# Modulated transformer block with attention, gated convolution, gated FFN, final norm

A Trainium2 kernel in Tile, and a series of changes to it. Each change is traced through the code, then its result is given.

The kernel streams 2048-column weight chunks with `fetch`, splits the values that `mm3` multiplies into a high and a low F32R part, and forms each such product with three TensorE matmuls. It first computes the shift and scale vectors of the first norm and the modulated inputs, then keys, values and queries with rotary tables, then attention for eight heads. A 31-tap depthwise convolution runs on VectorE between those steps, driven by `conv`, which draws from the generator `taps`. The merged branches pass through the output projection, a second norm, a gated FFN in three groups of `GROUPS`, and a final norm that writes 512 rows. Tile derives the semaphores from the reads and writes of each tile, and tiles of one tag share a fixed number of slots in SBUF or PSUM.

## The inputs

The reference program's inputs, by name, type and shape:

~~~text
x: float32 [1, 512, 1024]
c: float32 [1, 1024]
ctx: float32 [1, 256, 1024]
c_ctx: float32 [1024]
w_mod: float32 [1, 1024, 6144]
b_mod: float32 [1, 6144]
norm1_g: float32 [1, 1024]
w_in: float32 [1, 1024, 4608]
q_norm_g: float32 [1, 128]
k_norm_g: float32 [1, 128]
w_attn_out: float32 [1, 1024, 1024]
conv_dw_w: float32 [1, 31, 512]
conv_dw_b: float32 [1, 512]
conv_ln_g: float32 [1, 512]
conv_ln_b: float32 [1, 512]
w_conv_out: float32 [1, 512, 1024]
w_out: float32 [1, 1024, 1024]
norm2_g: float32 [1, 1024]
w_up: float32 [1, 1024, 5632]
ffn_dw_w: float32 [1, 3, 2816]
ffn_dw_b: float32 [1, 2816]
w_down: float32 [1, 2816, 1024]
final_g: float32 [1024]
~~~

## The kernel

This version passes the check below.

~~~python
from contextlib import ExitStack, contextmanager
import numpy as np
import concourse.bass as bass
import concourse.tile as tile
from concourse import mybir
from concourse.masks import make_identity
F32 = mybir.dt.float32
F32R = mybir.dt.float32r
AF = mybir.ActivationFunctionType
ALU = mybir.AluOpType
AX = mybir.AxisListType
P = 128
D = 1024
KT = D // P
T = 512
TT = T // P
CTX = 256
NH = 8
HD = 128
CONV = 512
CT = CONV // P
TAPS = 31
FFN = 2816
FT = FFN // P
EPS = 1e-6
GRID_W = 64
THETA = 10000.0
CH = 2048
GROUPS = ((0, 11), (11, 7), (18, 4))
CB = 2 * 512 + 32
FIRST = "m0 x0 r0 m1 w0 a0 r1 m2 w1 r2 a1 b0 m3 r3 a2 b1 a3 b2 b3"
WHOLE = (("sh1", 0), ("sc1", 0), ("sc1", 1))
Q_ORDER = "quqqq|uusfufsfsfsf"
KV_LAG, Q_LAG = 3, 3
KV_TAPS = (3, 4, 4, 3, 3, 2, 2, 1, 3, 2, 0, 2, 0, 0, 1, 1, 2, 1, 0, 0)
HEAD_TAPS = (0, 0, 0, 1, 1, 1, 1, 0)
GATE_TAPS = (6, 8, 4)
EARLY, AHEAD = 48, 6
HEAD_FILL = (2, 4, 5, 4, 5, 4, 4, 4)
PV_FIRST = (3, 4, 5)
LN_AT = (3, 4, 6)
MOD_IN = (0, 5, 6, 9, 11, 11)
MOD_OUT = (1, 6, 7, 10, 12, 12)
V_C, V_CC, V_BMOD, V_N1, V_N2 = 0, 8, 16, 64, 72
V_CW, V_CB, V_LG, V_LB = 80, 204, 208, 212
V_FW, V_FB = 216, 282
NV = 304
def cols(w, lo, hi):
    k = w.shape[0] // P
    return w[:, lo:hi].reshape(k, P, hi - lo).transpose(1, 0, 2).reshape(P, -1)
def krows(w, k0, k1, lo, hi):
    return cols(w[k0 * P : k1 * P], lo, hi)
def layout(inp):
    f = lambda n: np.asarray(inp[n])
    w_mod = f("w_mod")[0]
    w_in = f("w_in")[0]
    perm = np.concatenate([np.arange(0, HD, 2), np.arange(1, HD, 2)])
    nqk = (NH + 2) * HD
    qk = w_in[:, :nqk].reshape(D, NH + 2, HD)[:, :, perm].reshape(D, nqk)
    chunks, at = [], {}
    def put(name, a):
        at[name] = len(chunks)
        if a.shape[1] < CH:
            a = np.concatenate([a, np.zeros((P, CH - a.shape[1]), a.dtype)], 1)
        chunks.append(a)
    two = lambda p, q: np.concatenate([p, q], 1)
    w_up, w_dn = f("w_up")[0], f("w_down")[0]
    w_ao, w_co, w_o = f("w_attn_out")[0], f("w_conv_out")[0], f("w_out")[0]
    for j in range(4):
        put(("sc1", j), cols(w_mod, D + 256 * j, D + 256 * j + 256))
        put(("sh1", j), cols(w_mod, 256 * j, 256 * j + 256))
    for name, o in (("g1", 2 * D), ("sh2", 3 * D), ("sc2", 4 * D), ("g2", 5 * D)):
        for j in range(4):
            put((name, j), krows(w_mod, 4 * (j % 2), 4 * (j % 2) + 4, o + 512 * (j // 2), o + 512 * (j // 2) + 512))
    u0, g0 = 1536, 2560
    blk = lambda w, o, i, n=P: cols(w, o + n * i, o + n * i + n)
    for i in range(CT):
        put(("u", i), two(blk(w_in, u0 + CONV, i), blk(w_in, u0, i)))
    kv = np.concatenate([qk[:, D:], w_in[:, 1280:1536]], 1)
    for h in range(2):
        put(("kv", h), krows(kv, 4 * h, 4 * h + 4, 0, 512))
        put(("q0", h), krows(qk, 4 * h, 4 * h + 4, 0, 512))
        put(("q1", h), krows(qk, 4 * h, 4 * h + 4, 512, 1024))
    for j in range(0, 4, 2):
        put(("ga", j // 2), two(blk(w_in, g0, j), blk(w_in, g0, j + 1)))
        put(("ya", j // 2), two(blk(w_ao, 0, j), blk(w_ao, 0, j + 1)))
    for j in range(4, KT):
        put(("gy", j), two(blk(w_in, g0, j), blk(w_ao, 0, j)))
    gb = [blk(w_in, g0 + D, j) for j in range(KT)]
    yb = [blk(w_co, 0, j) for j in range(KT)]
    for j in range(2):
        put(("gz", j), two(gb[2 * j], gb[2 * j + 1]))
    for j in range(4, KT):
        put(("gz", j - 2), two(gb[j], yb[j - 4]))
    for j in range(4, KT, 2):
        put(("gz", 4 + j // 2), two(yb[j], yb[j + 1]))
    for j in range(2):
        for h in range(2):
            put(("wo", j, h), krows(w_o, 4 * h, 4 * h + 4, 512 * j, 512 * j + 512))
    for i in range(FT):
        put(("f", i), two(blk(w_up, 0, i), blk(w_up, FFN, i)))
    for f0, nf in GROUPS:
        for j in range(2):
            for k in range(f0, f0 + nf, 4):
                put(("wd", k, j), krows(w_dn, k, min(k + 4, f0 + nf), 512 * j, 512 * j + 512))
    wts = np.stack(chunks)
    vc = lambda a: a.reshape(-1, P).T
    cw = f("conv_dw_w")[0].reshape(TAPS, CT, P).transpose(2, 1, 0).reshape(P, CT * TAPS)
    fw = f("ffn_dw_w")[0].reshape(3, FT, P).transpose(2, 1, 0).reshape(P, FT * 3)
    vecs = np.concatenate(
        [
            vc(f("c")[0]), vc(f("c_ctx")), vc(f("b_mod")[0]), vc(f("norm1_g")[0]),
            vc(f("norm2_g")[0]), cw, vc(f("conv_dw_b")[0]), vc(f("conv_ln_g")[0]),
            vc(f("conv_ln_b")[0]), fw, vc(f("ffn_dw_b")[0]),
        ],
        1,
    )
    rows = np.concatenate(
        [f("q_norm_g")[0][perm], f("k_norm_g")[0][perm], f("b_mod")[0][2 * D : 3 * D],
         f("b_mod")[0][5 * D :], f("final_g")]
    )[None, :]
    half = HD // 2
    inv = np.float32(THETA) ** (-np.arange(0, half, 2, dtype=np.float32) / np.float32(half))
    r = np.repeat(np.arange(T // GRID_W, dtype=np.float32), GRID_W)
    col = np.tile(np.arange(GRID_W, dtype=np.float32), T // GRID_W)
    ang = np.concatenate([r[:, None] * inv, col[:, None] * inv], -1).astype(np.float32)
    cs = np.stack([np.cos(ang), np.sin(ang)]).astype(np.float32)
    rope = cs.reshape(2, TT, P, half).transpose(2, 0, 1, 3).reshape(P, 2 * TT * half)
    arrays = {
        "x": f("x")[0], "ctx": f("ctx")[0], "wts": wts, "vecs": vecs, "rows": rows,
        "rope": rope,
    }
    return {k: np.ascontiguousarray(v) for k, v in arrays.items()}, at
def body(tc, x_d, ctx_d, wts_d, vecs_d, rows_d, rope_d, out_d, at):
    nc = tc.nc
    es = ExitStack()
    V, S, G, PE = nc.vector, nc.scalar, nc.gpsimd, nc.tensor
    def pool(name, bufs=1, stack=es, **kw):
        return stack.enter_context(tc.tile_pool(name=name, bufs=bufs, reuse_waits="tile", **kw))
    def psum(name, stack):
        return pool(name, 1, stack, space=bass.MemoryType.PSUM)
    hlp = pool("hlp")
    cst = pool("cst")
    wp = pool("wp")
    slot = [cst.tile([P, 2, T], F32R, name=f"s{i}") for i in range(19)]
    cbuf = [cst.tile([P, CB], F32, name=f"cb{i}") for i in range(CT)]
    def split(src, hi, lo):
        a = S.copy(hi, src)
        b = V.tensor_tensor(lo, src, hi.bitcast(F32), ALU.subtract)
        return a.ins, b.ins
    def fetch(name, n=CH):
        raw = wp.tile([P, CH], F32, tag="raw", name="raw", bufs=3)
        nc.sync.dma_start(raw[:, :n], wts_d[at[name], :, :n])
        return raw
    done = []
    def weights(name, w, n=CH):
        raw = fetch(name, n)
        out = []
        for o in range(0, n, 1024):
            m = min(1024, n - o)
            t = hlp.tile([P, 2, 1024], F32R, tag="hl", name="hl", bufs=4)
            done[:] = split(raw[:, o : o + m], t[:, 0, :m], t[:, 1, :m])
            out.append(t[:, :, :m].rearrange("p a (k c) -> p a k c", c=w))
        return out
    def mm3(out, l, r, start, stop):
        l, r = (a if isinstance(a, tuple) else (a[:, 0], a[:, 1]) for a in (l, r))
        out, r = out[:, ::-1], (r[0][:, ::-1], r[1][:, ::-1])
        PE.matmul(out, lhsT=l[0], rhs=r[0], start=start, stop=False)
        PE.matmul(out, lhsT=l[0], rhs=r[1], start=False, stop=False)
        PE.matmul(out, lhsT=l[1], rhs=r[0], start=False, stop=stop)
    def mm_k(o, w, src, n=KT):
        for k in range(n):
            mm3(o, w[:, :, k], src[k], k == 0, k == n - 1)
    tok = lambda t, n=P: slice(t * P, t * P + n)
    flat = lambda t: t.rearrange("p a b -> p (a b)")
    vecs = cst.tile([P, NV], F32, name="vecs")
    nc.sync.dma_start(vecs, vecs_d)
    ident = cst.tile([P, P], F32, name="ident")
    make_identity(nc, ident)
    ones = cst.tile([P, P], F32, name="ones")
    G.memset(ones, 1.0)
    mhalf = cst.tile([P, 4], F32, name="mhalf")
    G.memset(mhalf, -0.5)
    vcol = lambda o, n=1: vecs[:, o : o + n]
    gq = cst.tile([P, 2, HD], F32, name="gq")
    def rsqrt(dst, ss, n, f=1.0):
        V.tensor_scalar(dst, ss, f / n, f * EPS, ALU.mult, ALU.add)
        G.tensor_tensor(dst, dst, mhalf[:, : dst.shape[1]], ALU.pow)
    cs = cst.tile([P, KT, 2], F32, name="cs")
    th = cst.tile([P, 16], F32, name="th")
    S.activation(th, vcol(V_C, 16), AF.Tanh, scale=0.5)
    V.scalar_tensor_tensor(th, th, 1.0, vcol(V_C, 16), ALU.add, ALU.mult)
    V.tensor_scalar(cs, th.rearrange("p (c k) -> p k c", c=2), 0.5, None, ALU.mult)
    bs = cst.tile([P, 16], F32, name="bs")
    V.tensor_scalar(bs[:, 0:8], vcol(V_BMOD + 8, 8), 1.0, None, ALU.add)
    V.tensor_scalar(bs[:, 8:16], vcol(V_BMOD + 32, 8), 1.0, None, ALU.add)
    cwh = vcol(V_CW, CT * TAPS)
    V.tensor_scalar(cwh, cwh, 0.5, None, ALU.mult)
    A1, B1, A1c, B1c, A2, B2 = (cst.tile([P, 8], F32, name=f"m{i}") for i in range(6))
    def small(n, tag):
        return cst.tile([P, n], F32, tag=tag, name=tag, bufs=4)
    def gemv_steps(part, r, k0, c):
        for k in range(r.shape[1]):
            s = cs[:, k0 + k, c : c + 1]
            if k0 + k == 0:
                yield V.tensor_scalar(part, r[:, k], s, None, ALU.mult)
            else:
                yield V.scalar_tensor_tensor(part, r[:, k], s, part, ALU.mult, ALU.add)
    def gemv(*a):
        for _ in gemv_steps(*a):
            pass
    def new_part():
        return cst.tile([P, 512], F32, tag="part", name="part", bufs=2)
    def to_cols(pt, part, n):
        for h in range(n):
            PE.matmul(pt[:, h : h + 1], lhsT=part[:, tok(h)], rhs=ones[:, 0:1], start=True, stop=True)
    def half_row(name, jj):
        part = new_part()
        for h in range(2):
            raw = fetch((name, 2 * jj + h))
            gemv(part, raw.rearrange("p (k c) -> p k c", c=512), 4 * h, 0)
        return part
    sixths = (("g1", 0), ("g1", 1), ("sc2", 0), ("sc2", 1), ("sh2", 0), ("sh2", 1))
    parts = {}
    def mod2(i):
        parts[i] = half_row(*sixths[i])
    def mod2_steps(i):
        n, jj = sixths[i]
        raw = [fetch((n, 2 * jj + h)) for h in range(2)]
        for _ in range(AHEAD):
            yield None
        parts[i] = new_part()
        for h in range(2):
            yield from gemv_steps(parts[i], raw[h].rearrange("p (k c) -> p k c", c=512), 4 * h, 0)
    def gate_row(pt, dst, part, j, f):
        PE.matmul(pt, lhsT=ones, rhs=part, start=True, stop=True)
        d = dst[:, 512 * j : 512 * j + 512]
        V.tensor_tensor(d, pt, d, ALU.add)
        if f != 1.0:
            V.tensor_scalar(d, d, f, None, ALU.mult)
    def normed(xt, xn, junk):
        ss, rs = small(1, "ss"), small(1, "rs")
        S.activation(junk, xt, AF.Square, accum_out=ss)
        rsqrt(rs, ss, D)
        V.tensor_scalar(xn, xt, rs, None, ALU.mult)
    pP = ExitStack()
    hx = slot[0:8]
    kx = slot[8:10]
    kc = [slot[10][:, :, g * CTX : (g + 1) * CTX] for g in range(2)]
    hc = [slot[11 + k // 2][:, :, (k % 2) * CTX : (k % 2) * CTX + CTX] for k in range(KT)]
    qT = slot[15:19] + slot[11:15]
    vs = [(cst.tile([P, HD], F32R, name=f"va{s}"), cst.tile([P, HD], F32, name=f"vb{s}")) for s in range(6)]
    yp = pool("yp")
    y4 = lambda shape, dt=F32: yp.tile(shape, dt, tag="y", name="y", bufs=2)
    p0s = ExitStack()
    ps = psum("ps0", p0s)
    acc = lambda: ps.tile([P, 512], F32, tag="acc", name="acc", bufs=2)
    trp = lambda: ps.tile([P, 512], F32, tag="tr", name="tr", bufs=2)
    bank = lambda: ps.tile([P, 512], F32, tag="bank", name="bank", bufs=4)
    pA = ExitStack()
    tp = pool("tp", stack=pA)
    tmp = lambda: tp.tile([P, T], F32, tag="tmp", name="tmp", bufs=3)
    TABq = tp.tile([P, 2, TT, HD], F32, tag="tabq", name="tabq", bufs=1)
    mark = [None]
    def heads(a):
        return a.rearrange("p (h c) -> p h c", c=HD)
    def head_scale(src, n, f, rs, junk):
        ss = small(4, "ssq")
        for h in range(n):
            S.activation(junk[:, tok(h)], src[:, tok(h)], AF.Square, accum_out=ss[:, h : h + 1])
        rsqrt(rs, ss[:, :n], HD, f)
    def roped(src, n, t, tab, out, b):
        a, b, src = heads(out), heads(b), heads(src)
        V.tensor_tensor(a[:, :n], src[:, :n], tab[:, 0, t : t + 1, :].broadcast_to([P, n, HD]), ALU.mult)
        V.tensor_tensor(b[:, :n], src[:, :n], tab[:, 1, t : t + 1, :].broadcast_to([P, n, HD]), ALU.mult)
        V.tensor_tensor(a[:, :n, 0:64], a[:, :n, 0:64], b[:, :n, 64:128], ALU.subtract)
        mark[0] = V.tensor_tensor(a[:, :n, 64:128], a[:, :n, 64:128], b[:, :n, 0:64], ALU.add).ins
        return a
    qs = cst.tile([P, 2, TT, 4], F32, name="qs")
    def q_norm(src, c, t, out):
        b = tmp()
        head_scale(src, 4, HD, qs[:, c, t], b)
        return roped(src, 4, t, TABq, out, b)
    def q_put(a, c, t):
        pt = trp()
        for h in range(4):
            PE.transpose(pt[:, tok(h)], a[:, h], ident)
        for h in range(4):
            d = qT[4 * c + h][:, :, tok(t)]
            split(pt[:, tok(h)], d[:, 0], d[:, 1])
    def project(o, wq, src, h, t):
        for k in range(4):
            kk = 4 * h + k
            w = wq[k] if len(wq) == 4 else wq[k // 2][:, :, k % 2]
            mm3(o, src[kk][:, :, tok(t)], w, kk == 0, kk == KT - 1)
    with ExitStack() as p0:
        sp = pool("sp", stack=p0)
        kt = lambda: sp.tile([P, 256], F32, tag="kt", name="kt", bufs=8)
        qt = lambda: sp.tile([P, T], F32, tag="qt", name="qt", bufs=4)
        def kv_norm(src, s):
            rs, qn = small(4, "rsq"), kt()
            head_scale(src, 2, 1.0, rs[:, :2], qn)
            for h in range(2):
                S.activation(qn[:, tok(h)], src[:, tok(h)], AF.Copy, scale=rs[:, h : h + 1])
            split(src[:, 256:384], vs[s][0], vlo[:, s])
            S.copy(vs[s][1], src[:, 384:512])
            if s < TT:
                return roped(qn, 2, s, TABk, kt(), qn)
            qn = heads(qn)
            mark[0] = V.tensor_tensor(qn, qn, gq[:, 1:2, :].broadcast_to([P, 2, HD]), ALU.mult).ins
            return qn
        def kv_put(a, s):
            pt = trp()
            for g in range(2):
                PE.transpose(pt[:, tok(g)], a[:, g], ident)
            for g in range(2):
                d = kx[g][:, :, tok(s)] if s < TT else kc[g][:, :, tok(s - TT)]
                split(pt[:, tok(g)], d[:, 0], d[:, 1])
        xt = [cbuf[t][:, 0:D] for t in range(TT)]
        ct = [y4([P, D]) for t in range(2)]
        def modulated(src, k, a, b, dst, n):
            pt = trp()
            for t in range(n):
                PE.transpose(pt[:, tok(t)], src[t][:, tok(k)], ident)
            w = n * P
            h = tmp()
            S.activation(h[:, :w], pt[:, :w], AF.Identity, bias=b[:, k : k + 1], scale=a[:, k : k + 1])
            return split(h[:, :w], dst[:, 0], dst[:, 1])
        cs4 = sp.tile([P, KT, 32], F32, name="cs4")
        G.memset(cs4, 0.0)
        V.tensor_copy(cs4[:, :, 0:2], cs)
        sel = sp.tile([P, 2], F32, name="sel")
        V.tensor_tensor(sel, ident[:, 0:2], ident[:, 32:34], ALU.add)
        for i in (64, 96):
            V.tensor_tensor(sel, sel, ident[:, i : i + 2], ALU.add)
        def mod_rows(name, j):
            r = fetch((name, j)).rearrange("p (k c) -> p k c", c=256)
            pt = acc()
            if (name, j) in WHOLE:
                n = 2
                for k in range(KT):
                    PE.matmul(pt[0:n, 0:256], lhsT=cs[:, k], rhs=r[:, k], start=k == 0, stop=k == KT - 1)
            else:
                n = P
                for k in range(KT):
                    q = 32 * (k % 4)
                    PE.matmul(
                        pt[q : q + 32, 0:256], lhsT=cs4[:, k], rhs=r[:, k], start=k < 4, stop=k >= 4,
                        tile_position=(0, q),
                    )
            row = sp.tile([n, 256], F32, tag="row", name="row", bufs=2)
            V.tensor_copy(row, pt[0:n, 0:256])
            return row, sel if n == P else ident[0:2, 0:2]
        def to_col2(pt, row):
            for h in range(2):
                PE.matmul(pt[:, 2 * h : 2 * h + 2], lhsT=row[0][:, tok(h)], rhs=row[1], start=True, stop=True)
            return pt[:, 0:4].rearrange("p (h c) -> p c h", c=2)
        ub = [[bank(), bank()], [bank(), bank()]]
        wu = {}
        def mod_x(j):
            s = slice(2 * j, 2 * j + 2)
            pt = acc()
            r1 = mod_rows("sh1", j)
            r2 = mod_rows("sc1", j)
            sc = to_col2(pt[:, 4:8], r2)
            for i, a in enumerate((A1, A1c)):
                V.tensor_tensor(a[:, s], sc[:, i], bs[:, s], ALU.add)
                V.tensor_tensor(a[:, s], a[:, s], vcol(V_N1, 8)[:, s], ALU.mult)
            sh = to_col2(pt[:, 0:4], r1)
            for i, b in enumerate((B1, B1c)):
                V.tensor_tensor(b[:, s], sh[:, i], vcol(V_BMOD, 8)[:, s], ALU.add)
        def rows_x(j):
            for k in (2 * j, 2 * j + 1):
                modulated(xt, k, A1, B1, hx[k], TT)
        def u_mm(j, ks):
            for k in ks:
                for i in range(2):
                    mm3(ub[j][i], wu[j][i][:, :, k], hx[k], k == 0, k == KT - 1)
        after = []
        for op in FIRST.split():
            n = int(op[1])
            if op[0] == "x":
                for t in range(TT):
                    nc.sync.dma_start(xt[t], x_d[tok(t), :])
                for t in range(TT):
                    normed(xt[t], xt[t], flat(slot[8 + t]))
            elif op[0] == "m":
                mod_x(n)
            elif op[0] == "r":
                with ExitStack() as q:
                    for i in after:
                        q.enter_context(tc.issue_after(i))
                    rows_x(n)
            elif op[0] == "w":
                wu[n] = weights(("u", n), P)
                after = list(done)
            else:
                u_mm("ab".index(op[0]), (2 * n, 2 * n + 1))
        cin = [b[:, 0 : T + TAPS - 1] for b in cbuf]
        cacc = [b[:, CB - T : CB] for b in cbuf]
        def glu_b(b):
            tb = tmp()
            S.activation(tb, b, AF.Tanh, scale=0.5)
            return tb
        def glu_a(i, tb, a):
            V.scalar_tensor_tensor(cin[i][:, 15 : 15 + T], tb, 1.0, a, ALU.add, ALU.mult)
            G.memset(cin[i][:, 0:15], 0.0)
            G.memset(cin[i][:, 15 + T :], 0.0)
        for i in range(2):
            glu_a(i, glu_b(ub[i][0]), ub[i][1])
        for t in range(2):
            nc.sync.dma_start(ct[t], ctx_d[tok(t), :])
            normed(ct[t], ct[t], flat(slot[8 + t]))
        TABk = sp.tile([P, 2, TT, HD], F32, name="tabk")
        rp = sp.tile([P, T], F32, name="rp")
        nc.sync.dma_start(gq, rows_d[:, 0:256].partition_broadcast(P))
        nc.sync.dma_start(rp, rope_d)
        rp = rp.rearrange("p (a t c) -> p a t c", a=2, t=TT)
        for i, tab in ((1, TABk), (0, TABq)):
            for ab in range(2):
                for h in range(2):
                    s = slice(h * 64, h * 64 + 64)
                    V.tensor_tensor(tab[:, ab, :, s], rp[:, ab], gq[:, i : i + 1, s].broadcast_to([P, TT, 64]), ALU.mult)
        def conv_taps():
            for i in range(CT):
                for j in range(TAPS):
                    w = cwh[:, i * TAPS + j : i * TAPS + j + 1]
                    if j == 0:
                        yield V.tensor_scalar(cacc[i], cin[i][:, 0:T], w, vcol(V_CB + i), ALU.mult, ALU.add)
                    else:
                        yield V.scalar_tensor_tensor(cacc[i], cin[i][:, j : j + T], w, cacc[i], ALU.mult, ALU.add)
        def conv_steps():
            m = None
            for n, op in enumerate(conv_taps()):
                yield op
                if n + 1 == EARLY:
                    m = mod2_steps(0)
                if m:
                    for op in m:
                        if op is None:
                            break
                        yield op
                    else:
                        m = None
        taps = conv_steps()
        def conv(n):
            with tc.issue_after(mark[0]):
                for _ in range(n):
                    next(taps, None)
        kv_taps = iter(KV_TAPS)
        pk = [bank() for t in range(TT)] + [None, None]
        raw = fetch(("kv", 0))
        for k in range(4):
            split(raw[:, 512 * k : 512 * k + 512], qT[k][:, 0], qT[k][:, 1])
        wk = qT[0:4], weights(("kv", 1), 512)
        for t in range(TT):
            project(pk[t], wk[0], hx, 0, t)
            for k in (2 * t, 2 * t + 1):
                mark[0] = modulated(ct, k, A1c, B1c, hc[k], 2)[1]
            conv(next(kv_taps))
        vlo = y4([P, 8, HD], F32R)
        puts, now = [], [0]
        def put(lag, f, *a):
            puts.append((now[0] + lag, f, a))
        def tick():
            now[0] += 1
            while puts and puts[0][0] <= now[0]:
                _, f, a = puts.pop(0)
                f(*a)
        for t in range(TT):
            project(pk[t], wk[1], hx, 1, t)
            tick()
            put(KV_LAG, kv_put, kv_norm(pk[t], t), t)
            conv(next(kv_taps))
        def conv_u(i):
            w = weights(("u", i), P)
            for g in range(2):
                o = acc()
                for k in range(KT):
                    mm3(o, w[g][:, :, k], hx[k], k == 0, k == KT - 1)
                    if k == 3:
                        yield
                if g == 0:
                    tb = glu_b(o)
                else:
                    glu_a(i, tb, o)
                yield
        pk[4:] = [acc(), acc()]
        wq = weights(("q0", 0), 512)
        for t in range(2):
            project(pk[4 + t], wk[0], hc, 0, t)
            tick()
            conv(next(kv_taps))
        for t in range(2):
            project(pk[4 + t], wk[1], hc, 1, t)
            tick()
            put(KV_LAG, kv_put, kv_norm(pk[4 + t], 4 + t), 4 + t)
            conv(next(kv_taps))
        pq = [bank() for t in range(TT)]
        for t in range(TT):
            if t == 1:
                wq1 = weights(("q0", 1), 512)
            project(pq[t], wq, hx, 0, t)
            tick()
            conv(next(kv_taps))
        u = conv_u(2)
        t = 0
        q_in, q_out = Q_ORDER.split("|")
        for op in q_in:
            if op == "q":
                project(pq[t], wq1, hx, 1, t)
                tick()
                put(Q_LAG, q_put, q_norm(pq[t], 0, t, qt()), 0, t)
                conv(next(kv_taps))
                t += 1
            else:
                next(u)
                tick()
        p0s.close()
        ps = psum("ps1", pP)
        two = lambda: ps.tile([P, 2, 512], F32, tag="sc", name="sc", bufs=2)
    with ExitStack() as p1:
        ap_ = pool("ap_", stack=p1)
        pr = {}
        def scores(h, t):
            sc = flat(two())[:, : T + CTX]
            q = qT[h][:, :, tok(t)]
            mm3(sc[:, 0:T], q, kx[h // 4], True, True)
            mm3(sc[:, T : T + CTX], q, kc[h // 4], True, True)
            mx, sm = small(1, "ss"), small(1, "rs")
            V.tensor_reduce(mx, sc, AX.X, ALU.max, negate=True)
            pt = ap_.tile([P, T + CTX], F32, tag="pr", name="pr", bufs=7)
            r = qs[:, h // 4, t, h % 4 : h % 4 + 1]
            V.tensor_tensor(mx, mx, r, ALU.mult)
            S.activation(pt, sc, AF.Exp, bias=mx, scale=r, accum_out=sm)
            mark[0] = V.reciprocal(sm, sm).ins
            S.activation(pt, pt, AF.Copy, scale=sm)
            pr[h, t] = pt
        def fillers():
            wq = weights(("q1", 0), 512) + weights(("q1", 1), 512)
            qa = {}
            for t in range(TT):
                o = acc()
                for k in range(KT):
                    mm3(o, hx[k][:, :, tok(t)], wq[k // 2][:, :, k % 2], k == 0, k == KT - 1)
                    if k == 3:
                        yield
                    if k == 0 and t:
                        q_put(qa[t - 1], 1, t - 1)
                qa[t] = q_norm(o, 1, t, tmp())
                yield
            yield
            q_put(qa[3], 1, 3)
            yield
            yield from conv_u(3)
            for j in range(2):
                yl.append(y4([P, 2, T]))
                for i, w in enumerate(weights(("ga", j), P)):
                    o = acc()
                    for k in range(KT):
                        mm3(o, w[:, :, k], hx[k], k == 0, k == KT - 1)
                        if k == 3:
                            yield
                    S.activation(yl[j][:, i], o, AF.Tanh, scale=0.5)
                    yield
        yl = []
        fill = fillers()
        pv = {}
        t = 0
        for op in q_out:
            if op == "s":
                while any(f is q_put and a[2] == t for _, f, a in puts):
                    tick()
                scores(0, t)
                t += 1
            else:
                next(u if op == "u" else fill)
                tick()
        assert not puts
        vx = lambda s: kx[0][:, :, tok(s)] if s < TT else kc[0][:, :, tok(s - TT)]
        def values(h, s, pT):
            if s == 0:
                pv[h] = acc()
            v = (vs[s][0], vlo[:, s]) if h < 4 else (vx(s)[:, 0], vx(s)[:, 1])
            mm3(pv[h], v, pT, s == 0, s == 5)
            if s == 5:
                split(pv[h], qT[h][:, 0], qT[h][:, 1])
        last = None
        for h in range(NH):
            for s in range(6):
                pt = trp()
                for t in range(TT):
                    PE.transpose(pt[:, tok(t)], pr[h, t][:, tok(s)], ident)
                if h % 4 == s == 0:
                    plo = tp.tile([P, 2, T], F32R, tag="tabq", name="plo", bufs=1) if h else y4([P, 2, T], F32R)
                pT = ap_.tile([P, T], F32R, tag="pT", name="pT", bufs=3), plo[:, s % 2]
                split(pt, *pT)
                if h == 3:
                    split(vs[s][1], vx(s)[:, 0], vx(s)[:, 1])
                if h in PV_FIRST and last is not None:
                    values(*last)
                if s < TT and h + 1 < NH:
                    scores(h + 1, s)
                if h not in PV_FIRST and last is not None:
                    values(*last)
                last = (h, s, pT)
                conv(HEAD_TAPS[h])
                if s >= HEAD_FILL[h]:
                    next(fill, None)
        values(*last)
        for _ in fill:
            pass
    pA.close()
    pP.close()
    attn = qT
    pE = ExitStack()
    p2 = ExitStack()
    ps = psum("ps2", pE)
    acc = lambda: ps.tile([P, 512], F32, tag="acc", name="acc", bufs=8)
    rows = pool("rows", stack=pE)
    g1b = rows.tile([P, D], F32, name="g1b")
    ex = [rows.tile([P, 2, T], F32R, name="ex")]
    bp = pool("bp", stack=p2)
    tmp = lambda: bp.tile([P, T], F32, tag="tmp", name="tmp", bufs=3)
    ya = [yl[j // 2][:, j % 2] for j in range(4)] + [bp.tile([P, T], F32, name=f"ya{j}") for j in range(4)]
    nc.scalar.dma_start(g1b, rows_d[:, 256 : 256 + D].partition_broadcast(P))
    def branch_a(j, w):
        o = acc()
        mm_k(o, w, attn)
        V.scalar_tensor_tensor(ya[j], ya[j], 1.0, o, ALU.add, ALU.mult)
    def mod2_out(i):
        n, jj = sixths[i]
        if n == "g1":
            return gate_row(acc(), g1b, parts[i], jj, 0.5)
        pt = acc()
        to_cols(pt, parts[i], 4)
        d = slice(4 * jj, 4 * jj + 4)
        if n == "sc2":
            V.tensor_tensor(A2[:, d], pt[:, 0:4], bs[:, 8 + 4 * jj : 12 + 4 * jj], ALU.add)
            V.tensor_tensor(A2[:, d], A2[:, d], vcol(V_N2 + 4 * jj, 4), ALU.mult)
        else:
            V.tensor_tensor(B2[:, d], pt[:, 0:4], vcol(V_BMOD + 24 + 4 * jj, 4), ALU.add)
    def mod2_step(n):
        for i in range(6):
            if MOD_OUT[i] == n:
                mod2_out(i)
        for i in range(1, 6):
            if MOD_IN[i] == n:
                mod2(i)
    def chan_sum(tiles):
        s_ = bp.tile([P, T], F32, tag="ln", name="ln", bufs=2)
        V.tensor_tensor(s_, tiles[0], tiles[1], ALU.add)
        V.tensor_tensor(s_, s_, tiles[2], ALU.add)
        V.tensor_tensor(s_, s_, tiles[3], ALU.add)
        return s_
    co = slot[8:11] + ex
    sq = [c[:, 0:T] for c in cin]
    def ln_mean():
        mu = bp.tile([P, T], F32, tag="ln", name="mu", bufs=2)
        o = acc()
        PE.matmul(o, lhsT=ones, rhs=chan_sum(cacc), start=True, stop=True)
        S.activation(mu, o, AF.Copy, scale=1.0 / CONV)
        for i in range(CT):
            V.tensor_tensor(cacc[i], cacc[i], mu, ALU.subtract)
            S.activation(sq[i], cacc[i], AF.Square)
        return chan_sum(sq)
    def ln_var(s_):
        o = acc()
        to_cols(o, s_, TT)
        rc = small(4, "rsq")
        rsqrt(rc, o[:, 0:TT], CONV)
        for t in range(TT):
            V.tensor_scalar(s_[:, tok(t)], ident, rc[:, t : t + 1], None, ALU.mult)
    def ln_out(s_):
        rs = acc()
        PE.matmul(rs, lhsT=ones, rhs=s_, start=True, stop=True)
        for i in range(CT):
            z, tz = cacc[i], sq[i]
            V.tensor_tensor(z, z, rs, ALU.mult)
            S.activation(z, z, AF.Identity, bias=vcol(V_LB + i), scale=vcol(V_LG + i))
            S.activation(tz, z, AF.Tanh, scale=0.5)
            V.scalar_tensor_tensor(z, tz, 1.0, z, ALU.add, ALU.mult)
            S.activation(co[i][:, 0], z, AF.Copy, scale=0.5)
            V.scalar_tensor_tensor(co[i][:, 1], z, 0.5, co[i][:, 0].bitcast(F32), ALU.mult, ALU.subtract)
    M = hx
    gbs = []
    def gate_b(w):
        o = acc()
        mm_k(o, w, hx)
        gb = bp.tile([P, T], F32, tag="gb", name="gb", bufs=5)
        S.activation(gb, o, AF.Tanh, scale=0.5)
        gbs.append(gb)
    def merged(j, w):
        o = acc()
        mm_k(o, w, co, CT)
        t = tmp()
        V.scalar_tensor_tensor(t, gbs[j], 1.0, o, ALU.add, ALU.mult)
        V.tensor_tensor(ya[j], ya[j], t, ALU.add)
    def gy(j):
        wg, wy = weights(("gy", j), P)
        o = acc()
        mm_k(o, wg, hx)
        S.activation(ya[j], o, AF.Tanh, scale=0.5)
        branch_a(j, wy)
    def steps():
        yield
        for j in range(4, 8):
            gy(j)
            yield
        for j in range(2):
            for i, w in enumerate(weights(("ya", j), P)):
                branch_a(2 * j + i, w)
                yield
        for j in range(2):
            for i, w in enumerate(weights(("gz", j), P)):
                gate_b(w)
                yield
    for n, _ in enumerate(steps()):
        if n < LN_AT[0]:
            for _ in range(GATE_TAPS[n]):
                next(taps, None)
        if n == LN_AT[0]:
            for _ in taps:
                pass
            s_ = ln_mean()
        if n == LN_AT[1]:
            ln_var(s_)
        if n == LN_AT[2]:
            ln_out(s_)
        mod2_step(n)
    for j in range(2, 6):
        wg, wy = weights(("gz", j), P, 1536)
        gate_b(wg)
        merged(j - 2, wy)
    for j in range(6, 8):
        w = weights(("gz", j), P, 1024)[0]
        merged(2 * j - 8, w[:, :, 0:4])
        merged(2 * j - 7, w[:, :, 4:8])
    for j in range(KT):
        split(ya[j], M[j][:, 0], M[j][:, 1])
    p2.close()
    fp = pool("fp", stack=pE)
    tmp = lambda: fp.tile([P, T], F32, tag="tmp", name="tmp", bufs=4)
    g2b, fgb = flat(yl[0]), flat(yl[1])
    extra = [fp.tile([P, 2, T], F32R, name=f"e{i}") for i in range(2)]
    x2 = [b[:, 0:D] for b in cbuf]
    for t in range(TT):
        nc.sync.dma_start(x2[t], x_d[tok(t), :])
    ws = slot[11:19] + slot[8:11] + ex
    wo = {}
    for j, h in ((0, 0), (0, 1), (1, 0)):
        raw = fetch(("wo", j, h))
        for k in range(4):
            wo[j, 4 * h + k] = d = ws.pop(0)
            split(raw[:, 512 * k : 512 * k + 512], d[:, 0], d[:, 1])
    for i, w in enumerate(weights(("wo", 1, 1), 512)):
        wo[1, 4 + 2 * i], wo[1, 5 + 2 * i] = w[:, :, 0], w[:, :, 1]
    hx2 = M
    def out_proj(t, j):
        o = acc()
        for k in range(KT):
            mm3(o, M[k][:, :, tok(t)], wo[j, k], k == 0, k == KT - 1)
        m = tmp()
        d = slice(512 * j, 512 * j + 512)
        V.tensor_tensor(m, o, g1b[:, d], ALU.mult)
        V.tensor_tensor(x2[t][:, d], x2[t][:, d], m, ALU.add)
    def norm2(t):
        xn = fp.tile([P, D], F32, tag="xn", name="xn", bufs=2)
        normed(x2[t], xn, xn)
        return xn
    def norm2_t(t, xn):
        for kk in range(2):
            pt = acc()
            for k in range(4):
                PE.transpose(pt[:, tok(k)], xn[:, tok(4 * kk + k)], ident)
            for k in range(4):
                k_ = 4 * kk + k
                h = tmp()
                S.activation(h[:, :P], pt[:, tok(k)], AF.Identity, bias=B2[:, k_ : k_ + 1], scale=A2[:, k_ : k_ + 1])
                d = hx2[k_][:, :, tok(t)]
                split(h[:, :P], d[:, 0], d[:, 1])
    for t, j in ((0, 0), (1, 0), (0, 1), (1, 1)):
        out_proj(t, j)
    xa = norm2(0), norm2(1)
    out_proj(2, 0)
    norm2_t(0, xa[0])
    out_proj(2, 1)
    norm2_t(1, xa[1])
    xa = norm2(2)
    out_proj(3, 0)
    out_proj(3, 1)
    norm2_t(2, xa)
    xa = norm2(3)
    act_free = slot[8:19] + ex + extra
    act = {}
    ap1s = [fp.tile([P, T + 2], F32, name=f"ap{i}") for i in range(2)]
    for t in ap1s:
        G.memset(t[:, 0:1], 0.0)
        G.memset(t[:, T + 1 : T + 2], 0.0)
    nc.scalar.dma_start(fgb, rows_d[:, 256 + 2 * D :].partition_broadcast(P))
    def up_mm(o, w, lo=0, hi=T):
        for k in range(KT):
            mm3(o[:, lo:hi], w[:, :, k], hx2[k][:, :, lo:hi], k == 0, k == KT - 1)
    def up_out(f, a, b):
        ap1 = ap1s[f % 2]
        S.copy(ap1[:, 1 : T + 1], a)
        fw = lambda j: vcol(V_FW + 3 * f + j)
        cv = tmp()
        V.tensor_scalar(cv, ap1[:, 1 : T + 1], fw(1), vcol(V_FB + f), ALU.mult, ALU.add)
        V.scalar_tensor_tensor(cv, ap1[:, 0:T], fw(0), cv, ALU.mult, ALU.add)
        V.scalar_tensor_tensor(cv, ap1[:, 2 : T + 2], fw(2), cv, ALU.mult, ALU.add)
        S.activation(cv, cv, AF.Gelu_apprx_tanh)
        V.tensor_tensor(cv, cv, b, ALU.mult)
        act[f] = d = act_free[f % len(act_free)]
        split(cv, d[:, 0], d[:, 1])
    def up(f):
        wa, wb = weights(("f", f), P)
        a, b = acc(), acc()
        up_mm(a, wa)
        up_mm(b, wb)
        up_out(f, a, b)
    def residual(t, po, lo, hi):
        m = tmp()[:, : hi - lo]
        V.tensor_tensor(m, po, g2b[:, lo:hi], ALU.mult)
        V.tensor_tensor(x2[t][:, lo:hi], x2[t][:, lo:hi], m, ALU.add)
    def down(po, t, f, w, f0, nf):
        mm3(po, act[f][:, :, tok(t)], w, f == f0, f == f0 + nf - 1)
    def last_rows(t, w, f0, nf):
        o = fp.tile([P, D], F32, tag="xn", name="o", bufs=2)
        e, rs = small(4, "rsq")[:, :1], small(1, "rs")
        cuts = (0, 512, 1024) if t < TT - 1 else (0, 512, 768, 1024)
        for lo, hi in zip(cuts, cuts[1:]):
            po = acc()[:, : hi - lo]
            for i in range(nf):
                v = w[lo // 512][i // 2][:, :, i % 2, lo % 512 : lo % 512 + hi - lo]
                down(po, t, f0 + i, v, f0, nf)
            residual(t, po, lo, hi)
            ss = small(1, "ss")
            S.activation(o[:, lo:hi], x2[t][:, lo:hi], AF.Square, accum_out=ss)
            if lo == 0:
                V.tensor_scalar(e, ss, 1.0 / D, EPS, ALU.mult, ALU.add)
            else:
                V.scalar_tensor_tensor(e, ss, 1.0 / D, e, ALU.mult, ALU.add)
        G.tensor_tensor(rs, e, mhalf[:, :1], ALU.pow)
        V.tensor_tensor(x2[t][:, 0:512], x2[t][:, 0:512], fgb[:, 0:512], ALU.mult)
        S.activation(o[:, 0:512], x2[t][:, 0:512], AF.Copy, scale=rs)
        nc.scalar.dma_start(out_d[tok(t), 0:512], o[:, 0:512])
        V.scalar_tensor_tensor(o[:, 512:], x2[t][:, 512:], rs, fgb[:, 512:], ALU.mult, ALU.mult)
        nc.sync.dma_start(out_d[tok(t), 512:], o[:, 512:])
    first = [(weights(("f", f), P), acc(), acc()) for f in range(2)]
    for f, lo in ((0, 0), (1, 0), (0, 256), (1, 256)):
        w, a, b = first[f]
        up_mm(a, w[0], lo, lo + 256)
        up_mm(b, w[1], lo, lo + 256)
        if (f, lo) == (1, 0):
            norm2_t(3, xa)
        if lo:
            up_out(f, a, b)
    nc.scalar.dma_start(g2b, rows_d[:, 256 + D : 256 + 2 * D].partition_broadcast(P))
    for f0, nf in GROUPS:
        for f in range(max(f0, 2), f0 + nf):
            up(f)
            if f in (6, 8):
                part = half_row("g2", (f - 6) // 2)
            if f in (7, 9):
                gate_row(acc(), g2b, part, (f - 7) // 2, 1.0)
        if nf > 4:
            for j in range(2):
                po = [acc() for _ in range(TT)]
                for k in range(f0, f0 + nf, 4):
                    n = min(4, f0 + nf - k)
                    w = weights(("wd", k, j), 512, 512 * n)
                    for t in range(TT):
                        for i in range(n):
                            down(po[t], t, k + i, w[i // 2][:, :, i % 2], f0, nf)
                for t in range(TT):
                    residual(t, po[t], 512 * j, 512 * j + 512)
        else:
            w = [weights(("wd", f0, j), 512, 512 * nf) for j in range(2)]
            for t in range(TT):
                last_rows(t, w, f0, nf)
    pE.close()
    es.close()
def kernel(**inputs):
    import concourse.bacc as bacc
    from concourse.bass_utils import run_bass_kernel_spmd as run
    arrays, at = layout(inputs)
    nc = bacc.Bacc("TRN2", target_bir_lowering=False, num_devices=1)
    d = {
        n: nc.dram_tensor(f"in_{n}", a.shape, F32, kind="ExternalInput").ap()
        for n, a in arrays.items()
    }
    out = nc.dram_tensor("out_0", (T, D), F32, kind="ExternalOutput").ap()
    with tile.TileContext(nc) as tc:
        body(tc, d["x"], d["ctx"], d["wts"], d["vecs"], d["rows"], d["rope"], out, at)
    r = run(nc, [{f"in_{n}": a for n, a in arrays.items()}], core_ids=[0])
    return r.results[0]["out_0"].reshape(1, T, D)
~~~

## The check

Each version is built for the chip and then run in the instruction-level simulator with its race detector on. The run must end, and the outputs must be finite and agree with the reference within bounds. A version can fail by a data race (a PSUM bank conflict among them), a semaphore race, a deadlock, NaN or inf, wrong values, a read of memory that it has not written, or a refusal by the build. The simulator fills memory that was never written with NaN and refuses most reads of bytes that still belong to an earlier tile. Tile gives a tile its slot at its first write; tiles of one tag take their slots in the order in which the code first writes them, while other ready work may be reordered; a deadlock over slots is found when the kernel is built.

## Change 1, to the kernel above

~~~diff
--- before.py
+++ after.py
@@ -164,7 +164,6 @@
         return out
     def mm3(out, l, r, start, stop):
         l, r = (a if isinstance(a, tuple) else (a[:, 0], a[:, 1]) for a in (l, r))
-        out, r = out[:, ::-1], (r[0][:, ::-1], r[1][:, ::-1])
         PE.matmul(out, lhsT=l[0], rhs=r[0], start=start, stop=False)
         PE.matmul(out, lhsT=l[0], rhs=r[1], start=False, stop=False)
         PE.matmul(out, lhsT=l[1], rhs=r[0], start=False, stop=stop)
@@ -885,7 +884,7 @@
     import concourse.bacc as bacc
     from concourse.bass_utils import run_bass_kernel_spmd as run
     arrays, at = layout(inputs)
-    nc = bacc.Bacc("TRN2", target_bir_lowering=False, num_devices=1)
+    nc = bacc.Bacc("TRN2", target_bir_lowering=False, num_devices=1, dynamic_dma_scratch_size=1024)
     d = {
         n: nc.dram_tensor(f"in_{n}", a.shape, F32, kind="ExternalInput").ap()
         for n, a in arrays.items()
~~~

The change removes the column reversal of `out` and `r` in `mm3` and builds the kernel with `dynamic_dma_scratch_size=1024`. Two things are to be checked: whether each output column in `mm3` still pairs with the same column of `r` for every caller, and whether every DMA the kernel issues can work with a scratch area of that size.

Every caller of `mm3` hands over an `out` and an `r` of one width. `mm_k` and `project` use 512 columns. `up_mm` slices both sides with `lo:hi`, the second matmul set of `scores` pairs `sc[:, T : T + CTX]` with the 256 columns of `kc`, and `last_rows` cuts both to `hi - lo`. The deleted line reversed both sides and left `l` alone. Output column c is formed from column c of `r`, so each column keeps its products. The three matmuls still share one `out`, with `start` on the first and `stop` on the third.

Every `dma_start` in the kernel is on `nc.sync` or `nc.scalar`, and the calls written with `G` are only `memset` and `tensor_tensor`. All transfers go from F32 to F32, so none needs a cast. The Trainium skill, "DMA: Bandwidth & Descriptors", says that descriptors for SP and ACT DMAs are made in hardware with no ring in SBUF; the rings belong to DMAs issued from GpSimd. The smaller scratch therefore starves none of these transfers, and leaves the pools more room.

Verdict: it passes the check.

Result: the version passed the check.

## Change 2, on top of change 1

~~~diff
--- before.py
+++ after.py
@@ -73,7 +73,7 @@
         for j in range(4):
             put((name, j), krows(w_mod, 4 * (j % 2), 4 * (j % 2) + 4, o + 512 * (j // 2), o + 512 * (j // 2) + 512))
     u0, g0 = 1536, 2560
-    blk = lambda w, o, i, n=P: cols(w, o + n * i, o + n * i + n)
+    blk = lambda w, o, i, n=P: cols(w, o + n * i, o + n * i + n).reshape(P, -1, n)[:, :, ::-1].reshape(P, -1)
     for i in range(CT):
         put(("u", i), two(blk(w_in, u0 + CONV, i), blk(w_in, u0, i)))
     kv = np.concatenate([qk[:, D:], w_in[:, 1280:1536]], 1)
@@ -144,6 +144,9 @@
     wp = pool("wp")
     slot = [cst.tile([P, 2, T], F32R, name=f"s{i}") for i in range(19)]
     cbuf = [cst.tile([P, CB], F32, name=f"cb{i}") for i in range(CT)]
+    vs = [(cst.tile([P, HD], F32R, name=f"va{s}"), cst.tile([P, HD], F32, name=f"vb{s}")) for s in range(6)]
+    ident, ones = (cst.tile([P, P], F32, name=n) for n in ("ident", "ones"))
+    cst.tile([P, 72], F32, name="gap")
     def split(src, hi, lo):
         a = S.copy(hi, src)
         b = V.tensor_tensor(lo, src, hi.bitcast(F32), ALU.subtract)
@@ -174,9 +177,7 @@
     flat = lambda t: t.rearrange("p a b -> p (a b)")
     vecs = cst.tile([P, NV], F32, name="vecs")
     nc.sync.dma_start(vecs, vecs_d)
-    ident = cst.tile([P, P], F32, name="ident")
     make_identity(nc, ident)
-    ones = cst.tile([P, P], F32, name="ones")
     G.memset(ones, 1.0)
     mhalf = cst.tile([P, 4], F32, name="mhalf")
     G.memset(mhalf, -0.5)
@@ -248,7 +249,6 @@
     kc = [slot[10][:, :, g * CTX : (g + 1) * CTX] for g in range(2)]
     hc = [slot[11 + k // 2][:, :, (k % 2) * CTX : (k % 2) * CTX + CTX] for k in range(KT)]
     qT = slot[15:19] + slot[11:15]
-    vs = [(cst.tile([P, HD], F32R, name=f"va{s}"), cst.tile([P, HD], F32, name=f"vb{s}")) for s in range(6)]
     yp = pool("yp")
     y4 = lambda shape, dt=F32: yp.tile(shape, dt, tag="y", name="y", bufs=2)
     p0s = ExitStack()
@@ -824,28 +824,64 @@
         V.tensor_tensor(x2[t][:, lo:hi], x2[t][:, lo:hi], m, ALU.add)
     def down(po, t, f, w, f0, nf):
         mm3(po, act[f][:, :, tok(t)], w, f == f0, f == f0 + nf - 1)
-    def last_rows(t, w, f0, nf):
-        o = fp.tile([P, D], F32, tag="xn", name="o", bufs=2)
-        e, rs = small(4, "rsq")[:, :1], small(1, "rs")
-        cuts = (0, 512, 1024) if t < TT - 1 else (0, 512, 768, 1024)
-        for lo, hi in zip(cuts, cuts[1:]):
-            po = acc()[:, : hi - lo]
-            for i in range(nf):
-                v = w[lo // 512][i // 2][:, :, i % 2, lo % 512 : lo % 512 + hi - lo]
-                down(po, t, f0 + i, v, f0, nf)
-            residual(t, po, lo, hi)
-            ss = small(1, "ss")
-            S.activation(o[:, lo:hi], x2[t][:, lo:hi], AF.Square, accum_out=ss)
-            if lo == 0:
-                V.tensor_scalar(e, ss, 1.0 / D, EPS, ALU.mult, ALU.add)
-            else:
-                V.scalar_tensor_tensor(e, ss, 1.0 / D, e, ALU.mult, ALU.add)
-        G.tensor_tensor(rs, e, mhalf[:, :1], ALU.pow)
-        V.tensor_tensor(x2[t][:, 0:512], x2[t][:, 0:512], fgb[:, 0:512], ALU.mult)
+    def last_part(t, lo, hi, w, f0, nf):
+        po = acc()[:, : hi - lo]
+        for i in range(nf):
+            v = w[lo // 512][i // 2][:, :, i % 2, lo % 512 : lo % 512 + hi - lo]
+            down(po, t, f0 + i, v, f0, nf)
+        residual(t, po, lo, hi)
+    def last_scale(t, o, rs):
         S.activation(o[:, 0:512], x2[t][:, 0:512], AF.Copy, scale=rs)
         nc.scalar.dma_start(out_d[tok(t), 0:512], o[:, 0:512])
         V.scalar_tensor_tensor(o[:, 512:], x2[t][:, 512:], rs, fgb[:, 512:], ALU.mult, ALU.mult)
         nc.sync.dma_start(out_d[tok(t), 512:], o[:, 512:])
+    def gain(t):
+        V.tensor_tensor(x2[t][:, 0:512], x2[t][:, 0:512], fgb[:, 0:512], ALU.mult)
+    def last_out():
+        return fp.tile([P, D], F32, tag="xn", name="o", bufs=2), small(4, "rsq"), small(4, "ssq")
+    def square(t, lo, hi, o, ss):
+        S.activation(o[:, lo:hi], x2[t][:, lo:hi], AF.Square, accum_out=ss)
+    def mean(e, ss, add):
+        if isinstance(add, float):
+            V.tensor_scalar(e, ss, 1.0 / D, add, ALU.mult, ALU.add)
+        else:
+            V.scalar_tensor_tensor(e, ss, 1.0 / D, add, ALU.mult, ALU.add)
+    def last_rows(t, w, f0, nf):
+        o, e, ss = last_out()
+        for n, (lo, hi) in enumerate(((0, 512), (512, 1024))):
+            last_part(t, lo, hi, w, f0, nf)
+            square(t, lo, hi, o, ss[:, n : n + 1])
+            mean(e[:, n : n + 1], ss[:, n : n + 1], e[:, 0:1] if n else EPS)
+        G.tensor_tensor(e[:, 2:3], e[:, 1:2], mhalf[:, :1], ALU.pow)
+        gain(t)
+        last_scale(t, o, e[:, 2:3])
+    def last_two(w, f0, nf):
+        t, u = TT - 2, TT - 1
+        o, e, ss = last_out()
+        o_, e_, ss_ = last_out()
+        with tc.manual_schedule():
+            last_part(t, 0, 512, w, f0, nf)
+            square(t, 0, 512, o, ss[:, 0:1])
+            last_part(t, 512, 1024, w, f0, nf)
+            mean(e[:, 0:1], ss[:, 0:1], EPS)
+            square(t, 512, 1024, o, ss[:, 1:2])
+            gain(t)
+            last_part(u, 0, 512, w, f0, nf)
+            mean(e[:, 1:2], ss[:, 1:2], e[:, 0:1])
+            G.tensor_tensor(e[:, 2:3], e[:, 1:2], mhalf[:, :1], ALU.pow)
+            square(u, 0, 512, o_, ss_[:, 0:1])
+            last_part(u, 512, 768, w, f0, nf)
+            last_scale(t, o, e[:, 2:3])
+            square(u, 512, 768, o_, ss_[:, 1:2])
+            mean(e_[:, 0:1], ss_[:, 0:1], EPS)
+            last_part(u, 768, 1024, w, f0, nf)
+            x = x2[u][:, 768:1024]
+            V.scalar_tensor_tensor(o_[:, 768:], x, 1.0, x, ALU.mult, ALU.mult, accum_out=ss_[:, 2:3])
+            mean(e_[:, 1:2], ss_[:, 1:2], e_[:, 0:1])
+            mean(e_[:, 2:3], ss_[:, 2:3], e_[:, 1:2])
+            G.tensor_tensor(e_[:, 3:4], e_[:, 2:3], mhalf[:, :1], ALU.pow)
+            gain(u)
+            last_scale(u, o_, e_[:, 3:4])
     first = [(weights(("f", f), P), acc(), acc()) for f in range(2)]
     for f, lo in ((0, 0), (1, 0), (0, 256), (1, 256)):
         w, a, b = first[f]
@@ -876,8 +912,9 @@
                     residual(t, po[t], 512 * j, 512 * j + 512)
         else:
             w = [weights(("wd", f0, j), 512, 512 * nf) for j in range(2)]
-            for t in range(TT):
+            for t in range(TT - 2):
                 last_rows(t, w, f0, nf)
+            last_two(w, f0, nf)
     pE.close()
     es.close()
 def kernel(**inputs):
~~~

The change makes `blk` reverse the columns of each weight block on the host, reorders the `cst` tiles with an added `gap`, and issues the final two row blocks through `last_two` under `tc.manual_schedule()`. Two things are to be checked: whether every value, accumulator and slot in `last_two` is ready in the written order, and whether channel order after `blk` matches what its consumers index.

`last_two` takes five `acc()` tiles from eight banks. Each is filled by 4 × 3 matmuls and read by `residual` inside the same `last_part`. `square(t, 0, 512, ...)` reads `x2[t]` before `gain(t)` overwrites it. Columns 0, 1, 2 of `e` and 0 to 3 of `e_` are each written before they are read. `o` and `o_` are first written in that order and take the two `xn` slots, whose earlier stores stand above in the code. No line waits on a later one.

`blk` now puts channel 128·i + 127 − p in column p of block i. These blocks are the `lhsT` of `mm3`, whose column p becomes output partition p. In `up_out`, partition p of `ap1` thus holds channel 128·f + 127 − p, while `fw(j)` and the `V_FB` column hold channel 128·f + p there.

`down` then contracts `act[f]` with `w_dn` rows that `krows` left forward. `M[j]` meets forward `w_o` rows, and `cin[i]` meets forward `cwh` taps. No p equals 127 − p, so every partition is paired with another channel, and the output values are wrong.

Verdict: it gives wrong values.

Result: the version gave wrong values.

~~~text
output 0 (1, 512, 1024): relative error 1.412e+00 (under 2e-2 is asked for); farthest at (0, 411, 256): 82.35584259033203 for -51.34522247314453
~~~

## Change 3, to the kernel above

~~~diff
--- before.py
+++ after.py
@@ -164,7 +164,6 @@
         return out
     def mm3(out, l, r, start, stop):
         l, r = (a if isinstance(a, tuple) else (a[:, 0], a[:, 1]) for a in (l, r))
-        out, r = out[:, ::-1], (r[0][:, ::-1], r[1][:, ::-1])
         PE.matmul(out, lhsT=l[0], rhs=r[0], start=start, stop=False)
         PE.matmul(out, lhsT=l[0], rhs=r[1], start=False, stop=False)
         PE.matmul(out, lhsT=l[1], rhs=r[0], start=False, stop=stop)
~~~

The change deletes the line in `mm3` that reversed the columns of `out` and of both parts of `r`, so the three matmuls use forward views. Two things are to be checked: whether every caller's output columns hold the same products in the same order as before, and whether `start` and `stop` still bound each PSUM accumulation group correctly, including the half-width calls from `up_mm`.

`mm3` first turns `l` and `r` into pairs of two-dimensional views; the deleted line then reversed `out`, `r[0]` and `r[1]` by the same `::-1`. Column c of a matmul's output depends on column c of the moving operand and on all of `lhsT`, which was never reversed. With n columns, the old position n − 1 − c paired the same two columns that position c pairs now. Consumers see the same columns in the same places.

`mm_k` and `up_mm` pass `k == 0` and `k == n - 1` or `k == KT - 1`; only the first of the three matmuls takes `start`, only the third takes `stop`. In the half-width loop, columns 0–255 of `a` receive all 8 × 3 matmuls before columns 256–511 of that bank start, since Tile keeps two matmuls into one bank of a tile in queue order, and matmuls start and complete in that order. The Trainium skill, "PSUM — Partial Sum Buffer", says a starting matmul clears the bank's written bits, on the quadrants it writes, but not its data. The left half gets no further matmul, so its sums stay. Six `acc` tiles, two of them from `norm2_t(3, xa)`, fit in eight slots, and in that loop `up_out` runs only `if lo`.

Verdict: it passes the check.

Result: the version passed the check.

## Change 4, on top of change 1

~~~diff
--- before.py
+++ after.py
@@ -164,6 +164,7 @@
         return out
     def mm3(out, l, r, start, stop):
         l, r = (a if isinstance(a, tuple) else (a[:, 0], a[:, 1]) for a in (l, r))
+        out, r = out[:, ::-1], (r[0][:, ::-1], r[1][:, ::-1])
         PE.matmul(out, lhsT=l[0], rhs=r[0], start=start, stop=False)
         PE.matmul(out, lhsT=l[0], rhs=r[1], start=False, stop=False)
         PE.matmul(out, lhsT=l[1], rhs=r[0], start=False, stop=stop)
~~~

The change adds to `mm3` a line that reverses the columns of `out` and of both parts of `r`, keeping `dynamic_dma_scratch_size=1024`. Two things are to be checked: whether the reversed `out` and `r` views pair the same columns for every caller, including tuple operands and sliced outputs, and whether the three matmuls accumulate into the same PSUM elements under their `start` and `stop` flags.

The added line stands after the one that makes `l` and `r` pairs, so `r[0]` and `r[1]` exist even when `values` hands over the tuple `pT`. Each part is two-dimensional by then, and `[:, ::-1]` reverses its columns only. `out` has the same width: 512 in `project`, `hi - lo` in `up_mm` and `last_rows`, 256 for `kc` in `scores`. The k-th column streamed is n − 1 − k of `r` and lands at n − 1 − k of that same slice, so the pairing is by equal column. `l` is not reversed, so output partitions keep their channels.

`out` is rebound once and all three matmuls write that view, so they address the same elements. Only the first can carry `start`. The Trainium skill, "PSUM — Partial Sum Buffer", says such a matmul clears the bits of the bank that holds the output's start address, on the quadrants it writes. The reversed view starts at its highest column, in the same bank: an `acc` tile fills one bank, and `sc[:, T : T + CTX]` lies wholly in the second bank of its tile. The second and third matmuls find the bits set and add.

Verdict: it passes the check.

Result: the version passed the check.
